# A change to a kernel

A Trainium2 kernel in Tile. Each change is traced through the code before it is run; then its result is given, and at the end why.

## The inputs

From the reference program:

~~~python
D_MODEL = 1024
BATCH = 1
SEQ = 512
DEPTH = 2
GRID_W = 64
CTX_LEN = 256
FOUR_GROUPS = 4
FOUR_GC = D_MODEL // 8
FOUR_WIDTH = FOUR_GROUPS * FOUR_GC
NA_HEADS = 8
NA_HEAD_DIM = D_MODEL // 16
NA_WIDTH = NA_HEADS * NA_HEAD_DIM
NA_WIN_ROWS = 8
NA_WIN_COLS = 16
POOL_SIZES = (2, 4, 8, 16)
POOL_GC = D_MODEL // len(POOL_SIZES)
MLP_HIDDEN = 4 * D_MODEL
N_MOD = 6
RMS_EPS = 1e-6
N_EVEN = (DEPTH + 1) // 2
N_ODD = DEPTH // 2
DEPTH_2 = 1
MEM_LEN = 256
HEAD_DIM = 64
NSA_HEADS = D_MODEL // 128
NSA_KV_HEADS = NSA_HEADS // 4
NSA_GROUP = NSA_HEADS // NSA_KV_HEADS
NSA_WIDTH = NSA_HEADS * HEAD_DIM
NSA_KV_WIDTH = NSA_KV_HEADS * HEAD_DIM
CMP_BLOCK = 32
CMP_STRIDE = 16
CMP_HIDDEN = 2 * HEAD_DIM
SLC_BLOCK = 64
N_SELECT = 8
WINDOW = 256
NSA_QBLOCK = SLC_BLOCK
GLA_HEADS = 4
GLA_DK = 64
GLA_DV = 128
GLA_KEY_WIDTH = GLA_HEADS * GLA_DK
GLA_VAL_WIDTH = GLA_HEADS * GLA_DV
GLA_GATE_RANK = 16
GLA_TAU = 16.0
GLA_CHUNK = 64
XATTN_HEADS = 4
XATTN_HEAD_DIM = 128
def setup_inputs(seed=0):
    out = dict(first_inputs(seed))
    for name, value in second_inputs(seed + 1).items():
        if name != "x":
            out[name + "_2"] = value
    return out
def setup_inputs(seed=0):
    import zlib
    import numpy as np
    out = dict(_drawn_inputs(seed))
    spreads = {}
    factors = {'norm1_g': 5.687,
     'q_norm_g': 8.0,
     'k_norm_g': 8.0,
     'rpb': 8.0,
     'ln_mix_g_2': 7.952,
     'nsa_gate_b_2': 8.0,
     'cmp_pos_k_2': 8.0,
     'cmp_w1_k_2': 6.755,
     'cmp_w2_k_2': 6.883,
     'cmp_pos_v_2': 7.015,
     'gla_b_alpha_2': 4.514,
     'gla_norm_g_2': 8.0,
     'ln_x_g_2': 8.0,
     'ln_mem_g_2': 8.0,
     'ln_ffn_g_2': 20.102,
     'conv_b_2': 26.399,
     'ln_final_g_2': 7.958}
    for name, (base, spread) in spreads.items():
        noise = np.random.default_rng([zlib.crc32(name.encode()), seed]).standard_normal(out[name].shape)
        drawn = base * np.exp(spread * noise) if base else spread * noise
        out[name] = __import__('jax').numpy.asarray(drawn.astype(out[name].dtype))
    for name, factor in factors.items():
        out[name] = (out[name] * factor).astype(out[name].dtype)
    return out
~~~

## The kernel

This version passes the check below. Parts that the changes do not touch are left out, as marked.

~~~python
import numpy as np
import concourse.bass as bass
import concourse.bacc as bacc
import concourse.tile as tile
from concourse import mybir
from concourse.bass_utils import run_bass_kernel_spmd
F32 = mybir.dt.float32
F32R = mybir.dt.float32r
I32 = mybir.dt.int32
AF = mybir.ActivationFunctionType
OP = mybir.AluOpType
AX = mybir.AxisListType
P = 128
T = 512
D = 1024
KT = D // P
EPS = 1e-6
MASKED = -1e30
PAGES = 54
# ... lines 20 to 25 stand in the diff
def _chunks(w, width):
    k, n = w.shape
    return np.ascontiguousarray(
        w.reshape(k // P, P, n // width, width).transpose(2, 1, 0, 3)).reshape(n // width, P, -1)
class _Vec:
    def __init__(self):
        self.at, self.n = {}, 0
    def add(self, name, n):
        self.at[name] = (self.n, n)
# ... lines 35 to 45 left out
    half = np.arange(P) // 64
# ... lines 47 to 59 left out
    for j, first, n in ((1, 0, 3), (0, 0, 2), (3, 2, 2)):
# ... lines 61 to 80 left out
    reset = np.ones((P, T), f)
# ... lines 82 to 90 left out
def _layout(x, c, ctx, c_ctx, w_mod, b_mod, norm1_g, norm2_g, w_in_even, w_four, q_norm_g, k_norm_g,
# ... lines 92 to 117 left out
    at = np.cumsum([0, 512, 768, 24, 256, 256, 512, 512, 16, 2048])
    qa, kv, ga, qb, kb, vb, rb, al, mg = [w[:, at[i]:at[i + 1]] for i in range(9)]
    order = [0, 4, 1, 5, 2, 6, 3, 7]
    qa = qa.reshape(D, 8, 64)[:, order].reshape(D, 512)
    kc, vc, ks, vs, kw, vw = [kv[:, i * P:(i + 1) * P] for i in range(6)]
    merge = mg.reshape(D, 2, KT, P).transpose(0, 2, 1, 3).reshape(D, 2048)
    qk = [m[:, i * P:(i + 1) * P] for i in range(2) for m in (qb, kb)]
    a["w_in2"] = _chunks(cat([kc, vc, ks, kw, qa] + qk + [rb, merge], axis=1), 256)
    tm = [cat([vs, vw, ga, al, vb[:, :P]], axis=1), vb[:, P:]]
    for i, m in enumerate(tm):
        n = m.shape[1]
        a[f"w_tm{i}"] = m.reshape(2, 4, P, n).transpose(0, 2, 1, 3).reshape(2, P, 4 * n)
    a["gate_b"] = nsa_gate_b_2
    for s, w1, w2 in (("k", cmp_w1_k_2, cmp_w2_k_2), ("v", cmp_w1_v_2, cmp_w2_v_2)):
        a["cmp_w1" + s] = w1[0].reshape(2, 16, 64, P).transpose(0, 2, 1, 3).reshape(P, 2048)
        a["cmp_w2" + s] = w2[0]
    a["w_alpha2"] = gla_w_alpha2_2[0]
    bn = w_branch_nsa_2[0].reshape(8, 64, D)[order].reshape(512, D)
    a["w_branch"] = _chunks(cat([bn, w_branch_gla_2[0]], axis=0), 256)
    a["w_out2"] = _chunks(w_out_2[0], 256)
    a["w_xq"] = _chunks(w_xq_2[0], 256)
    a["w_xkv"] = _chunks(w_xkv_2[0], 256)
    a["w_xo"] = _chunks(w_xo_2[0], 512)
    up = w_up_2[0].reshape(D, 2, 22, P).transpose(0, 2, 1, 3).reshape(D, 5632)
# ... lines 142 to 161 left out
    put("q_scale", np.concatenate([np.tile(0.125 / slopes[:4], (64, 1)), np.tile(0.125 / slopes[4:], (64, 1))]))
    a["vec"] = vec
    return {n: np.ascontiguousarray(m) for n, m in a.items()}
class Fill:
    def __init__(self, *gens):
        self.gens = list(gens)
    def add(self, *gens):
        self.gens += gens
    def pump(self, cost):
        while cost > 0 and self.gens:
            c = next(self.gens[0], None)
            if c is None:
                self.gens.pop(0)
            else:
                cost -= c
class Kernel:
# ... lines 178 to 182 left out
        self.wpool = pool("weights")
        self.pages = pool("pages")
        self.small = pool("small")
        self.psum = pool("psum", space=bass.MemoryType.PSUM)
        self.dram = pool("dram", space=bass.MemoryType.DRAM)
        self.stop = stop
    def name(self, s):
        self.count += 1
# ... lines 191 to 198 stand in the diff
        return self.psum.tile([P, 512], F32, tag=s, bufs=BANKS[s], name=self.name("ps" + s))
    def tiny(self, n, s=None):
        tag, bufs = (s, 1) if s else ("ty", 40)
        return self.small.tile([P, n], F32, tag=tag, bufs=bufs, name=self.name(s or "ty"))
    def v(self, name, i=0, n=1):
        s = VEC.at[name][0] + i
        return self.vec[:, s:s + n]
    def load(self, src, n):
        raw = self.wpool.tile([P, 2048], F32, tag="raw", bufs=3, name=self.name("raw"))
# ... lines 208 to 213 left out
        hi = self.wpool.tile([P, 2048], F32R, tag="hi", bufs=2, name=self.name("whi"))
# ... lines 215 to 219 left out
    def weights(self, src, k, width):
        n = k * width
        hi, lo = self.split(self.load(src, n), n)
        return tuple(w[:, :n].rearrange("p (k c) -> p k c", k=k) for w in (hi, lo))
    def mm3(self, ps, a, b, first, last):
        mm = self.nc.tensor.matmul
        mm(ps, a[0], b[0], start=first, stop=False)
        mm(ps, a[0], b[1], start=False, stop=False)
        mm(ps, a[1], b[0], start=False, stop=last)
    def dense(self, w, acts, evac, width=256, n0=0, tokens=512, banks="mm", together=False):
        k = len(acts)
        tiles = range(width // P)
        ps = {}
        order = [(n, i) for i in range(k) for n in tiles] if together else [(n, i) for n in tiles for i in range(k)]
        for n, i in order:
            if i == 0:
                ps[n] = self.ps(banks)
            cut = lambda x: x[:, i, n * P:(n + 1) * P]
            self.mm3(ps[n][:, :tokens], (cut(w[0]), cut(w[1])), acts[i], i == 0, i == k - 1)
            if i == k - 1:
                evac(n0 + n, ps[n])
            yield 0.66 * tokens / 512
# ... lines 242 to 254 stand in the diff
        shape = src.shape
        hi = hi if hi is not None else self.page("hi", F32R)[:, :shape[-1]]
        lo = lo if lo is not None else self.page("lo", F32R)[:, :shape[-1]]
        nc.scalar.copy(hi, src)
        nc.vector.tensor_tensor(lo, src, hi.bitcast(F32), OP.subtract)
        return hi, lo
    def rsqrt(self, ps, n, scale):
        nc = self.nc
        x, y, t = self.tiny(n), self.tiny(n), self.tiny(n)
        nc.vector.tensor_scalar(x, ps, scale, EPS, OP.mult, OP.add)
        nc.vector.tensor_scalar(y.bitcast(I32), x.bitcast(I32), -0.5, 1597463007.0, OP.mult, OP.add)
        for s in (1.0, 0.25, 1.0 / 16):
            nc.vector.tensor_tensor(t, y, y, OP.mult)
            nc.vector.scalar_tensor_tensor(t, t, s, x, OP.mult, OP.mult)
            nc.vector.scalar_tensor_tensor(y, t, -3.0, y, OP.add, OP.mult)
        nc.vector.tensor_scalar(y, y, -0.125, None, OP.mult)
        return y
# ... lines 272 to 276 left out
        nc.scalar.activation(y, y, AF.Exp, scale=-0.5)
# ... lines 278 to 296 left out
    def rstd_tokens(self, sums, tokens, tables=False):
        ps = self.ps()
        n = tokens // P
# ... lines 300 to 307 stand in the diff
        return ps
    def norm(self, sums, keep=True, tables=False):
        r = self.rstd_tokens(sums, 512, tables)
        ps = self.spread(r, 512)
        if not keep:
            return r, ps
        row = self.page("row")
# ... lines 315 to 318 left out
        for _ in range(n // 2):
# ... lines 320 to 322 left out
    def modulated(self, h, row, gain, shift, dst=None):
# ... lines 324 to 326 left out
        hi, lo = dst or (self.page("uh", F32R), self.page("ul", F32R))
        nc.scalar.activation(hi, t, AF.Identity, bias=shift)
# ... lines 329 to 332 left out
        hi, lo = self.page("uh", F32R), self.page("ul", F32R)
        nc.scalar.activation(hi, h, AF.Copy, scale=gain)
        nc.vector.scalar_tensor_tensor(lo, h, gain, hi.bitcast(F32), OP.mult, OP.subtract)
        return hi, lo
    def wide_rsqrt(self, ms, n):
        nc = self.nc
        y, t = self.work("wy")[:, :n], self.work("wt")[:, :n]
        nc.scalar.activation(y, ms, AF.Ln, bias=self.eps)
        nc.scalar.activation(y, y, AF.Exp, scale=-0.5)
        nc.scalar.square(t, y)
        nc.vector.scalar_tensor_tensor(t, ms, EPS, t, OP.add, OP.mult)
        nc.vector.scalar_tensor_tensor(y, t, -3.0, y, OP.add, OP.mult)
        return y
# ... lines 346 to 350 left out
        sm = self.const.tile([P, 256], F32, name="ksmall")
        nc.sync.dma_start(sm, self.a["k_small"])
        self.ident, self.block = sm[:, :P], sm[:, P:]
        self.ones = self.const.tile([P, 1], F32, name="ones")
        nc.vector.memset(self.ones, 1.0)
        self.ones_e = self.const.tile([P, P], F32, name="ones_e")
# ... lines 357 to 366 left out
        both = self.v("c", 0, 16)
        nc.scalar.activation(e, both, AF.Exp, scale=-1.0)
# ... lines 369 to 402 left out
        for _ in range(n):
# ... lines 404 to 419 left out
        rows = []
# ... lines 421 to 426 left out
    def mod_direct(self, g):
        nc = self.nc
        rows = [self.ps(), self.ps()]
        for kq in range(4):
            raw = self.load(self.a["w_mod_b"][4 * g + kq], 2048).rearrange("p (k c) -> p k c", k=2)
            for k in range(2):
# ... lines 433 to 438 stand in the diff
        line = self.dram.tile([1024], F32, tag="line", bufs=4, name=self.name("line"))
        for h, ps in enumerate(rows):
            row = self.work("mrow")
            nc.scalar.copy(row[0:1, :], ps[0:1, :])
            nc.gpsimd.dma_start(line[h * 512:(h + 1) * 512].rearrange("(o c) -> o c", o=1), row[0:1, :])
        got = self.tiny(8)
# ... lines 445 to 481 left out
        row, crow = got["row"], got["crow"]
# ... lines 483 to 486 left out
        vals = [self.page("val") for _ in range(4)]
        cvals = [self.page("cval") for _ in range(2)]
        for cc in range(2):
# ... lines 490 to 509 left out
        def first(i):
            self.go(projs[i])
            pairs[i]["pv"] = self.ps("v")
        units = []
# ... lines 514 to 517 left out
        fill = Fill(projs[1], self.some(four, 16), projs[2], self.some(four, 16), projs[3], four)
# ... lines 519 to 525 left out
        def evac(n, ps):
            nc.vector.scalar_tensor_tensor(x[n], ps, self.mv(0, 2, n), x[n], OP.mult, OP.add)
            self.square_into(sums, x[n])
        for cc in range(4):
# ... lines 530 to 533 left out
        for _ in range(n):
# ... lines 535 to 542 left out
        for cc in range(2):
# ... lines 544 to 548 left out
            ps = self.ps("mm")
# ... lines 550 to 556 left out
                ps = self.ps("mm")
# ... lines 558 to 564 left out
            ps = self.ps("mm")
# ... lines 566 to 578 left out
            ms = self.ps("mm")
# ... lines 580 to 589 left out
        for hh in range(2):
# ... lines 591 to 595 left out
            ps = self.ps("mm")
# ... lines 597 to 605 left out
    def transposed(self, parts):
        nc = self.nc
        out = []
        for s in range(0, len(parts), 4):
            some = parts[s:s + 4]
            ps = self.ps("t")
            for e, src in enumerate(some):
                n = src.shape[-1]
                nc.tensor.transpose(ps[:n, e * P:(e + 1) * P], src, self.ident)
            sb = self.work("pt")
            m = sum(src.shape[-1] == P for src in some) * P
            if m:
                nc.scalar.copy(sb[:, :m], ps[:, :m])
            if m < len(some) * P:
                k = some[-1].shape[-1]
                nc.vector.tensor_copy(sb[:k, m:m + P], ps[:k, m:m + P])
            out += [sb[:src.shape[-1], e * P:(e + 1) * P] for e, src in enumerate(some)]
        return out
    def weigh(self, dsts, weights, vals):
        for e in range(max(len(v) for v in vals)):
            for dst, ws, vs in zip(dsts, weights, vals):
                if e < len(vs):
                    self.nc.tensor.matmul(dst, vs[e], ws[e], start=e == 0, stop=e == len(vs) - 1)
    def na_unit(self, i, j, hh, pair, vals, cvals, y, first):
        nc = self.nc
        h = 2 * i + hh
        rows = slice(64 * hh, 64 * hh + 64)
        k0, n = ((0, 2), (0, 3), (1, 3), (2, 2))[j]
        w = n * P
        st = {}
# ... lines 636 to 644 left out
        def soft():
            sw, sc = st["s"]
            pw, pc = self.work("pw"), self.work("pc")
            b = pair["b", hh]
            bias = (b[1][:, :256], b[0][:, :384], b[0][:, :384], b[1][:, 256:])[j]
            m = self.tiny(4)
            nc.vector.tensor_tensor_reduce(pw[:, :w], sw[:, :w], bias, 1.0, -3e38, OP.add, OP.max, m[:, 0:1])
            nc.vector.reduce_max(m[:, 1:2], sc, AX.X)
            nm, r = self.tiny(1), self.tiny(1)
# ... lines 654 to 659 stand in the diff
            nc.vector.tensor_scalar(pc[:, :256], pc[:, :256], r, None, OP.mult)
            st["p"] = [pw[:, e * P:(e + 1) * P] for e in range(n)] + [pc[:, :P], pc[:, P:256]]
        def turn():
            pair["t", j, hh] = self.transposed(st["p"])
        def out():
            pv = pair["pv"]
            vs = [vals[k0 + e] for e in range(n)] + cvals
            self.weigh([pv[64 * k:64 * k + 64, j * P:(j + 1) * P] for k in range(2)],
                       [pair["t", j, k] for k in range(2)],
# ... lines 669 to 679 stand in the diff
        for g in range(4):
            hid = [None] * 8
            def act(n, ps):
                r, q = self.work("relu"), self.work("rsq")
# ... lines 684 to 711 left out
    def layer1_mixer(self, h, sums):
        nc = self.nc
        ip = self.tiny(64, "ip")
# ... lines 715 to 736 stand in the diff
                else:
                    s = m // 2
                    eng.tensor_tensor(nxt[:, first + s:end - s], cur[:, first:end - 2 * s],
# ... lines 740 to 762 stand in the diff
                    cut = lambda t: t[:, 2 * g + k, n * P:(n + 1) * P]
                    self.mm3(ps, (cut(w[0]), cut(w[1])), pooled[2 * g + k], k == 0, k == 1)
# ... lines 765 to 767 left out
        self.dump("hm1", h)
        return sums
    def memory_inputs(self):
# ... lines 771 to 776 left out
        acts = self.halves(KT)
        for i, (hi, lo) in enumerate(acts):
            g = self.v("ln_mem", i)
            nc.scalar.activation(hi, mx[i], AF.Copy, scale=g)
            nc.vector.scalar_tensor_tensor(lo, mx[i], g, hi.bitcast(F32), OP.mult, OP.subtract)
        r = self.rstd_tokens(self.squares(mx), 256, tables=True)
        ps = self.spread(r, 256)
        row = self.page("mrow")
        nc.scalar.copy(row[:, :256], ps[:, :256])
# ... lines 786 to 805 stand in the diff
                             k == 0, k == KT - 1)
                nc.scalar.activation(self.mem_v[j][:, cc * 256:(cc + 1) * 256], ps[:, :256], AF.Copy,
                                     scale=rs[:, j:j + 1])
    def mixer2(self, x, sums):
        nc = self.nc
        xa = [self.gained(x[i], self.v("ln_mix", i)) for i in range(KT)]
# ... lines 812 to 818 stand in the diff
        self.fetch(kb[0], self.a["k_nsa"][:, :512])
        self.fetch(kb[1][:, :439], self.a["k_nsa"][:, 512:951])
        b_slc, b_win, b_cmp = kb[0], kb[1][:, :384], kb[1][:, 384:439]
        feats = {}
        def keep(name):
            def evac(n, ps):
                t = self.page(name)
                nc.vector.tensor_tensor(t, ps, row, OP.mult)
                feats[name, n] = t
            return evac
# ... lines 829 to 855 stand in the diff
        gates = self.tiny(96, "gates")
        for j in range(4):
            g = gates[:, 24 * j:24 * j + 24]
# ... lines 859 to 893 stand in the diff
                        cut = lambda t: t[:, 4 * b + k, n * P:(n + 1) * P]
                        self.mm3(ps, (cut(wb[0]), cut(wb[1])), acts[k], k == 0, k == 3)
                    nc.vector.scalar_tensor_tensor(ts[b], ts[b], 1.0, ps, OP.add, OP.mult)
                nc.vector.tensor_tensor(ts[0], ts[0], ts[1], OP.add)
                mix[o] = self.hilo(ts[0])
# ... lines 899 to 903 left out
        def evac(n, ps):
            nc.vector.scalar_tensor_tensor(x[n], ps, 0.5, x[n], OP.mult, OP.add)
            self.square_into(sums, x[n])
        for cc in range(4):
# ... lines 908 to 910 left out
    def gelu2(self, x, ps):
        nc = self.nc
        t = self.work("ge")[:ps.shape[0], :ps.shape[1]]
        nc.scalar.copy(x, ps)
        nc.scalar.square(t, ps)
        nc.vector.tensor_scalar(t, t, 0.044715, 1.0, OP.mult, OP.add)
# ... lines 917 to 933 stand in the diff
            ps = self.ps()
            for j in range(16):
# ... lines 936 to 941 stand in the diff
            nc.scalar.copy(g[:, :62], ps[:, :62])
            ps = self.ps()
            dst = self.small.tile([P, 128], F32, tag="cmp" + s, bufs=1, name=self.name("cmp"))
            for hd in range(2):
                gh = g[:, hd * 31:hd * 31 + 31]
                if s == "k":
                    nc.tensor.matmul(ps[hd * 64:hd * 64 + 64, :31], w2[:, :64], gh, start=True, stop=True)
                else:
                    nc.tensor.matmul(ps[:31, hd * 64:hd * 64 + 64], gh, w2[:, :64], start=True, stop=True)
            if s == "k":
                nc.scalar.activation(dst[:, :31], ps[:, :31], AF.Copy, scale=0.5)
# ... lines 953 to 960 stand in the diff
        rows = slice(64 * kv, 64 * kv + 64)
        ns = (j + 1) * P
        nw = min(3, j + 1) * P
# ... lines 964 to 971 stand in the diff
            nc.tensor.matmul(s2[:, :nw], qj, feats["k", 1][rows, k0 * P:k0 * P + nw], start=True, stop=True)
            nc.tensor.matmul(s2[:, 384:415], qj, kcmp[rows, :31], start=True, stop=True)
            st["s"] = s1, s2
        def soft():
            s1, s2 = st["s"]
            p1, p2 = self.work("p1"), self.work("p2")
            b_slc, b_win, b_cmp = biases
            m, e = self.tiny(3), self.tiny(3)
            parts = ((p1[:, :ns], s1[:, :ns], b_slc[:, 512 - ns:]),
                     (p2[:, :nw], s2[:, :nw], b_win[:, 384 - nw:]),
                     (p2[:, 384:415], s2[:, 384:415], b_cmp[:, 24 - 8 * j:55 - 8 * j]))
            for b, (p, s, bias) in enumerate(parts):
                nc.vector.tensor_tensor_reduce(p, s, bias, slope, -1e20, OP.add, OP.max, m[:, b:b + 1])
# ... lines 985 to 990 stand in the diff
            c = self.tiny(3)
            nc.vector.tensor_tensor(c[:, 0:2], e[:, 0:2], gj[:, 1:3], OP.mult)
            nc.vector.tensor_tensor(c[:, 2:3], e[:, 2:3], gj[:, 0:1], OP.mult)
            for b, (p, _, _) in enumerate(parts):
                nc.vector.tensor_scalar(p, p, c[:, b:b + 1], None, OP.mult)
# ... lines 996 to 1014 stand in the diff
        w2 = self.work("wa2")
        self.fetch(w2[:16, :256], self.a["w_alpha2"])
# ... lines 1017 to 1047 stand in the diff
                                OP.subtract)
# ... lines 1049 to 1068 stand in the diff
                nc.tensor.matmul(ps[:, cut], k[rows, cut], q[rows, cut], start=True, stop=True)
            t = self.page("att")
# ... lines 1071 to 1106 stand in the diff
                for c in (2 * m, 2 * m + 1):
# ... lines 1108 to 1125 stand in the diff
        _, row = self.norm(sums)
        o = [None] * 4
        qs = [None] * 4
# ... lines 1129 to 1134 left out
        turns = {}
        units = [self.cross_unit(h, j, qs, o, turns, projs) for h in range(4) for j in range(4)]
# ... lines 1137 to 1139 left out
        def evac(n, ps):
            nc.vector.tensor_tensor(x[n], ps, x[n], OP.add)
            self.square_into(sums, x[n])
        for cc in range(2):
# ... lines 1144 to 1148 left out
        st = {}
# ... lines 1150 to 1177 left out
        xa = [self.gained(x[i], self.v("ln_ffn", i)) for i in range(KT)]
        _, row = self.norm(sums)
        sums, outs = [], []
        for g, (first, n) in enumerate(((0, 8), (8, 8), (16, 6))):
# ... lines 1182 to 1204 left out
            def evac(o, ps):
                nc.vector.tensor_tensor(x[o], ps, x[o], OP.add)
                if g == 2:
                    self.square_into(sums, x[o])
                    t = self.page("out")
                    nc.scalar.activation(t, x[o], AF.Copy, scale=self.v("ln_final", o))
                    outs.append(t)
# ... lines 1212 to 1217 left out
        _, row = self.norm(sums, keep=False)
# ... lines 1219 to 1221 left out
    def dump(self, name, tiles):
        if self.dbg:
            self.dbg(self, name, tiles)
# ... lines 1225 to 1250 left out
~~~

## The check

Each version is built for the chip and then run in the instruction-level simulator with its race detector on. The run must end, and the outputs must be finite and agree with the reference within bounds. A version can fail by a data race, a semaphore race, a deadlock, NaN or inf, wrong values, a read of memory that it has not written, or a refusal by the build. The simulator fills memory that was never written with NaN and refuses most reads of bytes that still belong to an earlier tile. Tile gives a tile its slot at its first write; tiles of one tag take their slots in the order in which the code first writes them, while other ready work may be reordered; a deadlock over slots is found when the kernel is built.

## Change 1, to the kernel above

~~~diff
--- before.py
+++ after.py
@@ -20,6 +20,8 @@
 WIDE = 528
 BANKS = {"mm": 2, "s": 3, "t": 2, "v": 1}
 WORK = 15
+EARLY = 4
+FILL2 = 3.5
 PERM = (np.arange(64)[:, None] + 64 * np.arange(8)[None, :]).reshape(-1)
 def _cols(v):
     return np.ascontiguousarray(v.reshape(-1, P).T)
@@ -191,8 +193,9 @@
         return f"{s}_{self.count}"
     def page(self, s, dtype=F32):
         return self.pages.tile([P, WIDE], dtype, tag="pg", bufs=PAGES, name=self.name(s))[:, :512]
-    def wide(self, s, dtype=F32):
-        return self.pages.tile([P, WIDE], dtype, tag="wk", bufs=WORK, name=self.name(s))
+    def wide(self, s, dtype=F32, page=False):
+        tag, bufs = ("pg", PAGES) if page else ("wk", WORK)
+        return self.pages.tile([P, WIDE], dtype, tag=tag, bufs=bufs, name=self.name(s))
     def work(self, s, dtype=F32):
         return self.wide(s, dtype)[:, :512]
     def ps(self, s="s"):
@@ -242,13 +245,14 @@
     def go(self, gen):
         for _ in gen:
             pass
-    def attend(self, units, fill, cost):
+    def attend(self, units, fill, cost, side=iter(())):
         deep = max(len(u) for u in units)
         for t in range(len(units) + deep - 1):
             for s in reversed(range(deep)):
                 u = t - s
                 if 0 <= u < len(units) and s < len(units[u]) and units[u][s]:
                     units[u][s]()
+            next(side, None)
             fill.pump(cost)
     def hilo(self, src, hi=None, lo=None):
         nc = self.nc
@@ -300,8 +304,8 @@
         for j in range(n):
             self.nc.tensor.matmul(ps[:, j:j + 1], sums[0][:, j * P:(j + 1) * P], self.ones, start=True, stop=True)
         return (self.rsqrt_act if tables else self.rsqrt)(ps[:, :n], n, 1.0 / D)
-    def spread(self, r, tokens):
-        ps = self.ps()
+    def spread(self, r, tokens, bank="s"):
+        ps = self.ps(bank)
         for j in range(tokens // P):
             self.nc.tensor.matmul(ps[:, j * P:(j + 1) * P], r[:, j:j + 1].to_broadcast([P, P]), self.ident,
                                   start=True, stop=True)
@@ -433,6 +437,7 @@
                 for h in range(2):
                     nc.tensor.matmul(rows[h][0:1, :], self.silu[:, 2 * kq + k, 0:1], raw[:, k, h * 512:(h + 1) * 512],
                                      start=kq == 0 and k == 0, stop=kq == 3 and k == 1)
+                    yield 0.86
         self.mod_columns(g, rows)
     def mod_columns(self, g, rows):
         nc = self.nc
@@ -654,6 +659,9 @@
             nc.vector.tensor_scalar(nm, m[:, 0:1], m[:, 1:2], -1.0, OP.max, OP.mult)
             nc.scalar.activation(pc[:, :256], sc, AF.Exp, bias=nm, accum_out=m[:, 3:4])
             nc.scalar.activation(pw[:, :w], pw[:, :w], AF.Exp, bias=nm, accum_out=m[:, 2:3])
+            st["e"] = m, r, pw, pc
+        def scale():
+            m, r, pw, pc = st["e"]
             nc.vector.tensor_tensor(r, m[:, 2:3], m[:, 3:4], OP.add)
             nc.vector.reciprocal(r, r)
             nc.vector.tensor_scalar(pw[:, :w], pw[:, :w], r, None, OP.mult)
@@ -669,11 +677,14 @@
                        [[v[:, (2 * i + k) * 64:(2 * i + k + 1) * 64] for v in vs] for k in range(2)])
             if j == 3:
                 y[4 + i] = self.hilo(pv)
-        return [scores, soft, None, turn, out if hh else None]
+        return [scores, soft, scale, turn, out if hh else None]
     def mlp(self, l, h, sums, to_natural=False):
         nc = self.nc
         _, row = self.norm(sums, keep=False, tables=True)
-        self.mod_direct((3, 9)[l])
+        if l == 0:
+            self.go(self.mod_direct(3))
+        else:
+            self.memory_values()
         sums = []
         u = [self.modulated(h[i], row, self.gain(1, l, i), self.mv(l, 3, i)) for i in range(KT)]
         out = h
@@ -715,22 +726,25 @@
         nc.sync.dma_start(ip, self.a["k_pool"])
         ps8 = self.tiny(8, "psg")
         nc.vector.tensor_tensor(ps8, self.v("pool_scale", 0, 8), self.modv[:, 48 + 16:48 + 24], OP.mult)
+        mem = Fill(self.memory_keys(), self.mod_direct(9))
+        mem.pump(0.1)
         _, row = self.norm(sums, keep=False, tables=True)
+        mem.pump(4)
         pooled = [None] * KT
-        for i in (6, 7, 4, 5, 2, 3, 0, 1):
+        edges = self.tiny(16 * KT, "edge")
+        def start(i):
             g = i // 2
             w = (2, 4, 8, 16)[g]
             t = self.work("mt")
             nc.vector.scalar_tensor_tensor(t, h[i], self.gain(0, 1, i), row, OP.mult, OP.mult)
-            up = self.wide("up")
+            up = self.wide("up", page=g >= 2)
             nc.vector.memset(up[:, 0:8], 0.0)
             nc.vector.memset(up[:, 520:528], 0.0)
             nc.scalar.activation(up[:, 8:520], t, AF.Identity, bias=self.mv(1, 0, i))
-            u = up[:, 8:520]
             cur, m = up, 1
-            eng = nc.gpsimd if g == 3 else nc.vector
+            eng = nc.gpsimd if g >= 2 else nc.vector
             while m < w:
-                nxt = self.wide("sm")
+                nxt = self.wide("sm", page=g >= 2)
                 if m == 1:
                     eng.tensor_tensor(nxt[:, 1:528], cur[:, 0:527], cur[:, 1:528], OP.add)
                     first, end = 1, 528
@@ -740,23 +754,34 @@
                                       cur[:, first + 2 * s:end], OP.add)
                     first, end = first + s, end - s
                 cur, m = nxt, 2 * m
-            s = cur[:, 8:520]
+            return i, w, up[:, 8:520], cur[:, 8:520]
+        def end(i, w, u, s):
+            g, k = i // 2, w // 2
             po = self.work("po")
-            nc.vector.scalar_tensor_tensor(po, s, 1.0 / w, u, OP.mult, OP.subtract)
-            k = w // 2
-            edge = self.tiny(16, "edge")
+            done = nc.vector.scalar_tensor_tensor(po, s, 1.0 / w, u, OP.mult, OP.subtract).ins
+            edge = edges[:, 16 * i:16 * i + 16]
             nc.vector.tensor_tensor(edge[:, :k], s[:, :k], ip[:, 16 * g:16 * g + k], OP.mult)
+            if k > 1:
+                nc.vector.tensor_tensor(edge[:, 8:8 + k], s[:, 512 - k:], ip[:, 16 * g + 8:16 * g + 8 + k], OP.mult)
             nc.vector.tensor_tensor(po[:, :k], edge[:, :k], u[:, :k], OP.subtract)
             if k > 1:
-                nc.vector.tensor_tensor(edge[:, 8:8 + k], s[:, 512 - k:], ip[:, 16 * g + 8:16 * g + 8 + k], OP.mult)
                 nc.vector.tensor_tensor(po[:, 512 - k:], edge[:, 8:8 + k], u[:, 512 - k:], OP.subtract)
             if i in (0, 3, 5, 7):
                 self.dump(f"pool{i}", [po])
             pooled[i] = self.hilo(po)
-        self.memory()
+            return done
+        far = [start(i) for i in (6, 7)]
+        near = [start(i) for i in (4, 5)]
+        for i in (2, 3, 0, 1):
+            done = end(*start(i))
+            mem.pump(4)
+        for st in near + far:
+            with self.tc.issue_after(done):
+                done = end(*st)
+        mem.pump(1e9)
         w = self.weights(self.a["w_pool"][0], 8, 256)
         sums = []
-        for g in (2, 1, 0, 3):
+        for g in (1, 0, 2, 3):
             for n in range(2):
                 ps = self.ps()
                 for k in range(2):
@@ -786,20 +811,23 @@
         rs = self.tiny(2, "memr")
         nc.vector.tensor_copy(rs, r)
         self.mem = acts, row, rs
-    def memory(self):
-        nc = self.nc
-        acts, row, rs = self.mem
+    def memory_keys(self):
+        nc = self.nc
+        acts, row, _ = self.mem
         self.mem_k = [self.page("memk"), self.page("memk")]
-        self.mem_v = [self.page("memv"), self.page("memv")]
         def key(n, ps):
             nc.vector.tensor_tensor(self.mem_k[n // 2][:, (n % 2) * 256:(n % 2) * 256 + 256], ps[:, :256],
                                     row[:, :256], OP.mult)
         for cc in range(2):
-            self.go(self.dense(self.weights(self.a["w_xkv"][cc], KT, 256), acts, key, n0=2 * cc, tokens=256))
+            yield from self.dense(self.weights(self.a["w_xkv"][cc], KT, 256), acts, key, n0=2 * cc, tokens=256)
+    def memory_values(self):
+        nc = self.nc
+        acts, _, rs = self.mem
+        self.mem_v = [self.page("memv"), self.page("memv")]
         for cc in range(2):
             w = self.weights(self.a["w_xkv"][2 + cc], KT, 256)
             for j in range(2):
-                ps = self.ps()
+                ps = self.ps("mm")
                 for k in range(KT):
                     cut = lambda t: t[:, j * P:(j + 1) * P]
                     self.mm3(ps[:, :256], (cut(acts[k][0]), cut(acts[k][1])), (w[0][:, k], w[1][:, k]),
@@ -812,7 +840,7 @@
         r, row = self.norm(sums, tables=True)
         kept = self.dram.tile([KT, P, T], F32, name="kept")
         for i in range(KT):
-            nc.gpsimd.dma_start(kept[i], x[i])
+            nc.scalar.dma_start(kept[i], x[i])
         rs = self.tiny(4, "rs4")
         nc.vector.tensor_copy(rs, r)
         kb = [self.page("kb"), self.page("kb")]
@@ -829,27 +857,34 @@
         def w_in2(i):
             return self.weights(self.a["w_in2"][i], KT, 256)
         self.go(self.dense(w_in2(0), xa, keep("c"), together=True))
-        kcmp, vcmp = self.compress(feats["c", 0], feats["c", 1])
-        self.dump("kcmp", [kcmp[:, :31]])
+        cmps = []
+        compress = self.compress(feats["c", 0], feats["c", 1], cmps)
+        next(compress)
         tm = [[self.page("tm") for _ in range(4)] for _ in range(2)]
-        for half, n in ((0, 424), (1, 384)):
+        def token_major(half, n, bank):
             ws = [self.weights(self.a[f"w_tm{half}"][s], 4, n) for s in range(2)]
             for j in range(4):
-                ps = self.ps()
+                ps = self.ps(bank)
                 for k in range(KT):
                     w = ws[k // 4]
                     cut = lambda t: t[:, j * P:(j + 1) * P]
                     self.mm3(ps[:, :n], (cut(xa[k][0]), cut(xa[k][1])), (w[0][:, k % 4], w[1][:, k % 4]),
                              k == 0, k == KT - 1)
+                    yield 0.5
                 nc.scalar.activation(tm[half][j][:, :n], ps[:, :n], AF.Copy, scale=rs[:, j:j + 1])
+        self.go(token_major(0, 424, "s"))
+        decays = self.gla_decays(tm)
+        next(compress)
         self.go(self.dense(w_in2(1), xa, keep("k")))
-        qs = []
+        next(compress)
+        kcmp, vcmp = cmps
+        self.dump("kcmp", [kcmp[:, :31]])
+        qs = {}
         def keep_q(n, ps):
-            t = self.page("q")
-            nc.vector.scalar_tensor_tensor(t, ps, self.v("q_scale", n), row, OP.mult, OP.mult)
-            qs.append(t)
-        for cc in range(2):
-            self.go(self.dense(w_in2(2 + cc), xa, keep_q, n0=2 * cc))
+            qs[n] = self.page("q")
+            nc.vector.scalar_tensor_tensor(qs[n], ps, self.v("q_scale", n), row, OP.mult, OP.mult)
+        self.go(self.dense(w_in2(2), xa, keep_q))
+        late_q = self.dense(w_in2(3), xa, keep_q, n0=2)
         gb = self.tiny(24, "gb")
         src = self.a["gate_b"]
         nc.sync.dma_start(gb, bass.AP(tensor=src.tensor, offset=src.offset, ap=[[0, P], [1, 24]]))
@@ -859,35 +894,50 @@
             nc.vector.tensor_tensor(g, tm[0][j][:, 256:280], gb, OP.add)
         nc.scalar.activation(gates, gates, AF.Tanh, scale=0.5)
         nc.vector.tensor_scalar(gates, gates, 0.5, 0.5, OP.mult, OP.add)
-        o_nsa = [self.page("on") for _ in range(4)]
-        o_gla = []
-        units = []
-        for j in range(4):
-            turn = {}
-            for i in range(4):
-                for kv in range(2):
-                    units.append(self.nsa_unit(j, i, kv, turn, qs, feats, kcmp, vcmp, tm[0], (b_slc, b_win, b_cmp),
-                                               gates, o_nsa))
-        fill = Fill(self.gla(o_gla, w_in2, xa, row, tm))
-        self.attend(units, fill, 2.0)
+        o_nsa, o_gla = [None] * 4, [None] * 4
+        turns = {}
+        def first(i):
+            if i == 2:
+                self.go(late_q)
+        units = [self.nsa_unit(j, i, kv, turns, qs, feats, kcmp, vcmp, tm[0], (b_slc, b_win, b_cmp), gates, o_nsa,
+                               first)
+                 for i in range(4) for j in range(4) for kv in range(2)]
+        shared = {}
+        def project(what, n):
+            def evac(m, ps):
+                t = self.page("g" + what)
+                nc.vector.tensor_tensor(t, ps, row, OP.mult)
+                if what == "r":
+                    th = self.work("th")
+                    nc.scalar.activation(th, t, AF.Tanh, scale=0.5)
+                    nc.vector.scalar_tensor_tensor(t, th, 1.0, t, OP.add, OP.mult)
+                shared.setdefault((what, n), []).append(t)
+            yield from self.dense(w_in2((4 if what == "qk" else 6) + n), xa, evac)
+        gated = {}
+        def gate(o):
+            def evac(_, ps):
+                t = self.page("gt")
+                nc.vector.tensor_tensor(t, ps, row, OP.mult)
+                nc.scalar.activation(t, t, AF.Tanh, scale=0.5)
+                gated.setdefault(o, []).append(t)
+            yield from self.dense(w_in2(8 + o), xa, evac)
+        fill = Fill(late_q, project("qk", 0), token_major(1, 384, "mm"), project("r", 0), project("qk", 1),
+                    project("r", 1), *[gate(o) for o in range(EARLY)])
+        side = self.gla(o_gla, tm, decays, shared)
+        self.attend(units, fill, FILL2, side)
         fill.pump(1e9)
+        for _ in side:
+            pass
         self.dump("o_nsa", o_nsa)
         self.dump("o_gla", o_gla)
-        o_nsa = [self.hilo(t) for t in o_nsa]
-        o_gla = [self.hilo(t) for t in o_gla]
         mix = [None] * KT
         for cc in range(4):
             wb = self.weights(self.a["w_branch"][cc], KT, 256)
             for n in range(2):
                 o = 2 * cc + n
-                ts = []
-                def gate(_, ps):
-                    t = self.work("gt")
-                    nc.vector.tensor_tensor(t, ps, row, OP.mult)
-                    nc.scalar.activation(t, t, AF.Tanh, scale=0.5)
-                    ts.append(t)
-                self.go(self.dense(w_in2(8 + o), xa, gate))
-                us = []
+                if o not in gated:
+                    self.go(gate(o))
+                ts = gated[o]
                 for b, acts in enumerate((o_nsa, o_gla)):
                     ps = self.ps()
                     for k in range(4):
@@ -917,17 +967,22 @@
         nc.vector.tensor_tensor(t, t, x, OP.mult)
         nc.scalar.activation(t, t, AF.Tanh, scale=0.7978845608028654)
         nc.vector.scalar_tensor_tensor(x, t, 1.0, x, OP.add, OP.mult)
-    def compress(self, kc, vc):
-        nc = self.nc
-        res = []
-        for s, src in (("k", kc), ("v", vc)):
-            z = self.wpool.tile([P, 2048], F32, tag="raw", bufs=3, name=self.name("z"))[:, :992]
+    def compress(self, kc, vc, res):
+        nc = self.nc
+        names = "kv"
+        zs, w1s, w2s, gs = [], [], [], []
+        both = self.wpool.tile([P, 2048], F32, tag="raw", bufs=3, name=self.name("z"))
+        for at, s, src in zip((0, 992), names, (kc, vc)):
+            z = both[:, at:at + 992]
             for hd in range(2):
                 rows = slice(hd * 64, hd * 64 + 64)
                 nc.gpsimd.dma_start(z[0:64, hd * 496:hd * 496 + 496], src[rows, :496])
                 nc.gpsimd.dma_start(z[64:128, hd * 496:hd * 496 + 496], src[rows, 16:512])
             z = z.rearrange("p (n j) -> p n j", j=16)
-            nc.vector.tensor_tensor(z, z, self.v("pos_" + s, 0, 16)[:, None, :].to_broadcast([P, 62, 16]), OP.add)
+            nc.gpsimd.tensor_tensor(z, z, self.v("pos_" + s, 0, 16)[:, None, :].to_broadcast([P, 62, 16]), OP.add)
+            zs.append(z)
+        yield
+        for s, z in zip(names, zs):
             w1 = self.load(self.a["cmp_w1" + s], 2048).rearrange("p (j m) -> p j m", j=16)
             w2 = self.work("cw2")
             self.fetch(w2[:, :64], self.a["cmp_w2" + s])
@@ -936,6 +991,10 @@
                 nc.tensor.matmul(ps[:62, :P], z[:, :, j], w1[:, j], start=j == 0, stop=j == 15)
             g = self.work("cg")
             self.gelu2(g[:62, :P], ps[:62, :P])
+            gs.append(g)
+            w2s.append(w2)
+        yield
+        for s, w2, g in zip(names, w2s, gs):
             ps = self.ps()
             nc.tensor.transpose(ps[:, :62], g[:62, :P], self.ident[:62, :62])
             g = self.work("cgt")
@@ -953,8 +1012,8 @@
             else:
                 nc.scalar.activation(dst[:31, :], ps[:31, :128], AF.Copy, scale=0.5)
             res.append(dst)
-        return res
-    def nsa_unit(self, j, i, kv, turns, qs, feats, kcmp, vcmp, tm, biases, gates, o_nsa):
+        yield
+    def nsa_unit(self, j, i, kv, turns, qs, feats, kcmp, vcmp, tm, biases, gates, o_nsa, first):
         nc = self.nc
         h = 4 * kv + i
         slope = 2.0 ** -(h + 1)
@@ -964,8 +1023,9 @@
         k0 = j + 1 - nw // P
         st = {}
         def scores():
-            if i == 0 and kv == 0:
-                turns["pv"] = self.ps("v")
+            if j == 0 and kv == 0:
+                first(i)
+                turns["pv", i] = self.ps("v")
             qj = qs[i][rows, j * P:(j + 1) * P]
             s1, s2 = self.ps("s"), self.ps("s")
             nc.tensor.matmul(s1[:, :ns], qj, feats["k", 0][rows, :ns], start=True, stop=True)
@@ -985,6 +1045,9 @@
             nc.vector.tensor_scalar(m, m, -1.0, None, OP.mult)
             for b, (p, _, _) in enumerate(parts):
                 nc.scalar.activation(p, p, AF.Exp, bias=m[:, b:b + 1], accum_out=e[:, b:b + 1])
+            st["e"] = parts, e, p1, p2
+        def scale():
+            parts, e, p1, p2 = st["e"]
             nc.vector.tensor_scalar(e, e, 1e-30, None, OP.max)
             nc.vector.reciprocal(e, e)
             gj = gates[:, 24 * j + 3 * h:24 * j + 3 * h + 3]
@@ -996,19 +1059,18 @@
             st["p"] = ([p1[:, k * P:(k + 1) * P] for k in range(j + 1)]
                        + [p2[:, k * P:(k + 1) * P] for k in range(nw // P)] + [p2[:, 384:415]])
         def turn():
-            turns[i, kv] = self.transposed(st["p"])
+            turns[j, kv] = self.transposed(st["p"])
         def out():
-            pv = turns["pv"]
+            pv = turns["pv", i]
             vals = [[tm[k][:, g * 64:g * 64 + 64] for k in range(j + 1)]
                     + [tm[k0 + k][:, P + g * 64:P + g * 64 + 64] for k in range(nw // P)]
                     + [vcmp[:31, g * 64:g * 64 + 64]] for g in range(2)]
-            self.weigh([pv[64 * g:64 * g + 64, i * P:(i + 1) * P] for g in range(2)],
-                       [turns[i, g] for g in range(2)], vals)
-            if i == 3:
-                for t in range(4):
-                    nc.scalar.copy(o_nsa[t][:, j * P:(j + 1) * P], pv[:, t * P:(t + 1) * P])
-        return [scores, soft, None, turn, out if kv else None]
-    def gla(self, out, w_in2, xa, row, tm):
+            self.weigh([pv[64 * g:64 * g + 64, j * P:(j + 1) * P] for g in range(2)],
+                       [turns[j, g] for g in range(2)], vals)
+            if j == 3:
+                o_nsa[i] = self.hilo(pv)
+        return [scores, soft, scale, turn, out if kv else None]
+    def gla_decays(self, tm):
         nc = self.nc
         reset = self.page("kg")
         self.fetch(reset, self.a["k_gla"][:, P:])
@@ -1017,31 +1079,32 @@
         ps = self.ps()
         for j in range(4):
             nc.tensor.transpose(ps[:16, j * P:(j + 1) * P], tm[0][j][:, 280:296], self.ident)
-        al = self.page("al")
+        al = self.work("al")
         nc.scalar.copy(al[:16, :], ps[:16, :])
+        out = []
         for n in range(2):
-            yield from self.gla_pair(out, n, w_in2, xa, row, tm, reset, w2, al)
-    def gla_pair(self, out, n, w_in2, xa, row, tm, reset, w2, al):
+            ps = self.ps()
+            nc.tensor.matmul(ps, w2[:16, n * P:(n + 1) * P], al[:16, :], start=True, stop=True)
+            z, e, b = self.work("gz"), self.work("ge"), self.page("gb")
+            nc.scalar.activation(z, ps, AF.Identity, bias=self.v("b_alpha", n))
+            nc.scalar.activation(e, z, AF.Abs)
+            nc.scalar.activation(e, e, AF.Exp, scale=-1.0)
+            nc.scalar.activation(e, e, AF.Ln, bias=self.ones)
+            nc.vector.scalar_tensor_tensor(z, z, 0.0, e, OP.min, OP.subtract)
+            nc.vector.tensor_tensor_scan(b, reset, z, 0.0, OP.mult, OP.add)
+            out.append(b)
+        return out
+    def gla(self, out, tm, decays, shared):
+        for n in range(2):
+            while len(shared.get(("qk", n), ())) < 2:
+                yield
+            yield from self.gla_pair(out, n, tm, decays[n], shared)
+    def gla_pair(self, out, n, tm, b, shared):
         nc = self.nc
         def val(m, h, rows=slice(0, P)):
             return tm[0][m][rows, 296:424] if h == 0 else tm[1][m][rows, (h - 1) * P:h * P]
-        qk = []
-        def keep(_, ps):
-            t = self.page("gqk")
-            nc.vector.tensor_tensor(t, ps, row, OP.mult)
-            qk.append(t)
-        yield from self.dense(w_in2(4 + n), xa, keep)
-        q, k = qk
-        ps = self.ps()
-        nc.tensor.matmul(ps, w2[:16, n * P:(n + 1) * P], al[:16, :], start=True, stop=True)
+        q, k = shared["qk", n]
         z, e = self.work("gz"), self.work("ge")
-        nc.scalar.activation(z, ps, AF.Identity, bias=self.v("b_alpha", n))
-        nc.scalar.activation(e, z, AF.Abs)
-        nc.scalar.activation(e, e, AF.Exp, scale=-1.0)
-        nc.scalar.activation(e, e, AF.Ln, bias=self.ones)
-        nc.vector.scalar_tensor_tensor(z, z, 0.0, e, OP.min, OP.subtract)
-        b = self.work("gb")
-        nc.vector.tensor_tensor_scan(b, reset, z, 0.0, OP.mult, OP.add)
         b3 = b.rearrange("p (c t) -> p c t", t=64)
         last = b3[:, :, 63:64]
         nc.vector.tensor_tensor(z.rearrange("p (c t) -> p c t", t=64), last.to_broadcast([P, 8, 64]), b3,
@@ -1049,20 +1112,22 @@
         decay = self.tiny(8, "dec")
         nc.scalar.activation(decay, b3[:, :, 63], AF.Exp, scale=1.0 / 16)
         nc.scalar.activation(z, z, AF.Exp, scale=1.0 / 16)
-        nc.vector.tensor_tensor(z, k, z, OP.mult)
         nc.scalar.activation(e, b, AF.Exp, scale=-1.0 / 16)
         nc.scalar.activation(b, b, AF.Exp, scale=1.0 / 16)
+        yield
+        nc.vector.tensor_tensor(z, k, z, OP.mult)
         nc.vector.tensor_tensor(k, k, e, OP.mult)
         nc.vector.scalar_tensor_tensor(q, q, 0.125, b, OP.mult, OP.mult)
-        ps = self.ps()
+        yield
+        ps = self.ps("mm")
         for m in range(4):
             nc.tensor.transpose(ps[:, m * P:(m + 1) * P], z[:, m * P:(m + 1) * P], self.ident)
         ktok = self.page("ktok")
         nc.scalar.copy(ktok, ps)
-        yield 1.3
+        yield
         att = []
         for hh in range(2):
-            ps = self.ps()
+            ps = self.ps("mm")
             rows = slice(64 * hh, 64 * hh + 64)
             for m in range(4):
                 cut = slice(m * P, (m + 1) * P)
@@ -1071,36 +1136,33 @@
             nc.vector.tensor_tensor(t.rearrange("p (b i) -> p b i", b=4), ps.rearrange("p (b i) -> p b i", b=4),
                                     self.glamask[:, None, :].to_broadcast([P, 4, P]), OP.mult)
             att.append(t)
-            yield 0.9
+            yield
+        while len(shared.get(("r", n), ())) < 2:
+            yield
         st = [self.page("st"), self.page("st")]
         def state(c):
             return st[c // 4][:, (c % 4) * P:(c % 4 + 1) * P]
-        incs = [self.ps(), self.ps()]
-        def inc(c):
-            return incs[c % 2][:, (c // 2) * P:(c // 2 + 1) * P]
-        for c in range(7):
-            m, rows = c // 2, slice(64 * (c % 2), 64 * (c % 2) + 64)
-            for hh in range(2):
-                nc.tensor.matmul(inc(c)[64 * hh:64 * hh + 64], ktok[rows, m * P + 64 * hh:m * P + 64 * hh + 64],
-                                 val(m, 2 * n + hh, rows), start=True, stop=True)
-                yield 0.22
-        for c in range(7):
-            if c == 0:
-                nc.vector.tensor_copy(state(c), inc(c))
-            else:
-                nc.vector.scalar_tensor_tensor(state(c), state(c - 1), decay[:, c:c + 1], inc(c), OP.mult, OP.add)
-        srs = []
-        def keep_r(_, ps):
-            t, th = self.page("r"), self.work("th")
-            nc.vector.tensor_tensor(t, ps, row, OP.mult)
-            nc.scalar.activation(th, t, AF.Tanh, scale=0.5)
-            nc.vector.scalar_tensor_tensor(t, th, 1.0, t, OP.add, OP.mult)
-            srs.append(t)
-        yield from self.dense(w_in2(6 + n), xa, keep_r)
+        for odd in range(2):
+            ps = self.ps("mm")
+            inc = lambda c: ps[:, (c // 2) * P:(c // 2 + 1) * P]
+            for c in range(odd, 7, 2):
+                m, rows = c // 2, slice(64 * odd, 64 * odd + 64)
+                for hh in range(2):
+                    nc.tensor.matmul(inc(c)[64 * hh:64 * hh + 64], ktok[rows, m * P + 64 * hh:m * P + 64 * hh + 64],
+                                     val(m, 2 * n + hh, rows), start=True, stop=True)
+            if not odd:
+                for t in range(2):
+                    nc.scalar.copy(st[t].rearrange("p (m o i) -> p m o i", o=2, i=P)[:, :, 0],
+                                   ps[:, t * 2 * P:(t + 1) * 2 * P].rearrange("p (m i) -> p m i", i=P))
+                yield
+        for c in range(1, 7):
+            nc.vector.scalar_tensor_tensor(state(c), state(c - 1), decay[:, c:c + 1], inc(c) if c % 2 else state(c),
+                                           OP.mult, OP.add)
+        yield
         for hh in range(2):
             h = 2 * n + hh
             rows = slice(64 * hh, 64 * hh + 64)
-            ps = self.ps()
+            ps = self.ps("mm")
             for m in range(4):
                 a = att[hh][:, m * P:(m + 1) * P]
                 nc.tensor.matmul(ps[:, m * P:(m + 1) * P], val(m, h), a, start=True, stop=False)
@@ -1108,18 +1170,21 @@
                     if c:
                         nc.tensor.matmul(ps[:, c * 64:(c + 1) * 64], state(c - 1)[rows],
                                          q[rows, c * 64:(c + 1) * 64], start=False, stop=c % 2 == 1)
-                yield 1.0
             o, sq = self.page("go"), self.work("gsq")
             nc.scalar.copy(o, ps)
-            nc.scalar.square(sq, o)
-            ms = self.ps()
-            nc.tensor.matmul(ms, self.ones_e, sq, start=True, stop=True)
-            rr = self.wide_rsqrt(ms, 512)
-            nc.vector.tensor_scalar(o, o, self.v("gla_g"), -0.25, OP.mult, OP.mult)
-            nc.vector.tensor_tensor(o, o, rr, OP.mult)
-            nc.vector.tensor_tensor(o, o, srs[hh], OP.mult)
-            out.append(o)
-            yield 0.9
+            nc.scalar.square(sq, ps)
+            yield
+            ps = self.ps("mm")
+            for j in range(4):
+                nc.tensor.matmul(ps[:, j:j + 1], sq[:, j * P:(j + 1) * P], self.ones, start=True, stop=True)
+            r = self.rsqrt(ps[:, :4], 4, 1.0 / P)
+            sr = shared["r", n][hh]
+            nc.vector.scalar_tensor_tensor(o, o, 0.5, sr, OP.mult, OP.mult)
+            yield
+            ps = self.spread(r, 512, "mm")
+            nc.vector.scalar_tensor_tensor(o, o, self.v("gla_g"), ps, OP.mult, OP.mult)
+            out[h] = self.hilo(o)
+            yield
     def cross(self, x, sums):
         nc = self.nc
         xa = [self.gained(x[i], self.v("ln_x", i)) for i in range(KT)]
~~~

### Trace

1. Hunks in order.
- Constants `EARLY = 4`, `FILL2 = 3.5`.
- `wide(page=)`: tag "pg" (54 slots) or "wk" (15).
- `attend`: one `next(side)` per tick before `fill.pump`.
- `spread(bank=)`: PSUM tag selectable.
- `mod_direct`: becomes a generator, holds two "s" tiles over yields.
- `na_unit`, `nsa_unit`: new stage `scale`.
- `mlp`: `mod_direct(3)` or `memory_values()`.
- `layer1_mixer`: `mem` fill, `start`/`end` split, `edges` (128 columns), `issue_after`.
- `memory_keys`/`memory_values`: tag "mm".
- `kept` store moves to the scalar queue.
- `mixer2`: staged `compress`, `token_major`, new unit order, `fill`, `side`.
- `compress`: one "raw" tile `both`, GpSimd add.
- `gla_decays`, `gla`, `gla_pair`: "mm" banks, new state chain, new norm.

2. `layer1_mixer`. `memory_keys` yields 0.33 × 64 = 21.1. Pumps before the last: 0.1 + 4 + 4×4 = 20.1 plus overshoots below 0.33 each, at most about 22. `mod_direct` therefore starts at the last pump at the earliest. `row` is an "s" tile (`keep=False`), read last in `start(1)`; then `rows` takes two "s" tiles, three at most. `edges[:, 16*i:16*i+16]` ends at 128. In `end`, each edge part is written before its subtract. The GpSimd chain works partition to same partition on SBUF pages, legal. `mod_direct(9)` finishes in `mem.pump(1e9)`, before `mlp(1)` reads `mv(1, 5, n)`.

3. `compress`. `both` uses columns 0..991 and 992..1983 of 2048. It holds one of three "raw" slots until stage two; loads for `w_tm0` and `w1` rotate through the other two. `w2s`, `gs` are four "wk" tiles over a yield. Three `next` calls match three yields, and `cmps` is full after the third. `gla_decays` reads `tm[0][j][:, 280:296]`, written by `token_major(0, 424, "s")` just above.

4. Fill costs. `dense` yields 0.66 sixteen times (10.56). `token_major` yields 0.5 thirty-two times. A pump of 3.5 takes yields until the cost is ≤ 0: six of 0.66 or seven of 0.5.
- t0–t1: `late_q` 12 yields. t2: 4 (0.86 left), `qk0` 2.
- t3: `qk0` to 8. t4: to 14. t5: 15, 16 (2.18 left; evac runs before the last yield), `token_major` yields 1–5.
- t6: yields 6–12. t7: 13–19. t8: 20–26. t9: 27–32, evac j=3, then `r0` yield 1.
- t10: `r0` to 7. t11: to 13. t12: to 16, `qk1` 3.
`first(2)` at unit 16 finds `late_q` spent; `qs[2]` exists since t1.

5. Side timing (side runs before the pump). `shared["qk",0]` has 2 entries after t5. t6: exps, yield. t7: multiplies. t8: `ps("mm")`, transposes, `ktok`. t9, t10: `att`. t11, t12: waiting on "r". t13: even increments. t14: odd increments and chain. `val` reads `tm[1]` from t13, written by t9. Closed.

6. "mm" slots, `BANKS["mm"] = 2`. The fill holds one open accumulation at a time; each side tile is written and read inside one segment (`ps` of the odd pass is read in the same segment's chain). Two live, fits.

7. Weight tags against the side: is there a cycle? `token_major` loads `ws` = two pairs; "hi" has `bufs=2`, so both slots are held until j=3's matmuls. In the passing version the same held. The next `weights` call (`r0`) comes at t9 after all `token_major` matmuls are written, and the previous holder `qk0` ended at t5. The side uses no weights. No cycle arises. The "lo" tag is in lines left out.

8. Units. Unit u = 8i + 2j + kv; `turn` at u+3, `out` at u+4 for odd u. `turns[j,0]` (u−1) is written at u+2, `turns[j,1]` at u+3; the next overwrite of key (j,0) is at u+10. The "v" tag has one slot: `turns["pv",1]` is made at t8, but first written by `out` of unit 9 at t13; `hilo(pv)` for i=0 is unit 7's `out` at t11. Columns j·128 for j=0..3 on both partition halves are all written before `hilo`. `weigh` groups sit in different quadrant pairs.

9. "s" slots: `scores` takes two of three per tick; `soft` of the previous unit is written first in the tick (`reversed`) and is the only reader of s1, s2 in `nsa_unit`. The side no longer uses "s".

10. "wk" slots, 15. At tick t, after `out`: p1, p2 live from `soft` (u+1) to `turn` (u+3). `transposed` parts: j=3 has 4+3+1 = 8 parts, 2 "pt"; j=0 has 3, one; j=1 has 5, two; j=2 has 7, two. At an out tick, before `out`: 4 pt, plus p tiles of two units and after `turn` frees one pair. Peak on a non-out tick: 2 pt (kv0) held, `turn` of kv1 needs 2 more while its 2 p live, another 2 p in `scale`, then `soft` 2: about 4 + 4 = 8. Side adds z, e (t6–t8) or `sq`, fill adds `th`. About 11 of 15. `w2` "wa2" ends in `gla_decays`.

11. State chain. Even c = 0,2,4,6 fill `ps` columns 0..511, both halves. The copy puts inc(0), inc(2) at `st[0]` columns 0 and 256, that is state(0), state(2); inc(4), inc(6) go to state(4), state(6). Odd c = 1,3,5 write columns 0..383, and only those are read. state(7) is never read: the output loop reads state(c−1), c ≤ 7. Row tiles 0 and 64 go to separate tiles. Recurrence as before.

12. GLA norm values. Old: `wide_rsqrt` returns −2/rms, times −0.25 gives 0.5/rms, times `sr` = 2·silu. New: `rsqrt` of sum/128 + EPS, times 0.5·`sr`, times `gla_g`. Equal if `ones_e` is 1/128 (left out). `rsqrt` tiny tiles ("ty", 40 slots): `r` lives one tick. `e` in `scale` lives one tick more.

13. "pg" slots, 54, can they run out? Held through attend: xa 16, row 1, kb 2, feats k 2, tm 8, `mem_k`/`mem_v` 4 = 33; x is spilled to `kept`, its pages presumably free (lines left out). Varying, around t14: qs 3, decays 1–2, q/k 2–4, ktok 1, att 2, st 2, r 2, `o_nsa[0]` 2: 33 + 17 = 50. Later: gates start after `r1` (about t18) and finish near t29, 8 pages. Pair 1 starts about t21. At t27–t29: qs 1, `o_nsa` 6, `o_gla` 4, gates 8, pair 1 q 1, att 2, st 2, r 2, go 1: 33 + 27 = 60 as written order. The excess must wait for frees: kb, feats k, q, tm[0] (9) free only at the end of the units. Gates wait for pages, holding "mm" banks that pair 1 needs; `o_nsa[3]` and `o_gla[2..3]` are written after the gates in tag order. Units need no new page until `hilo` at t35 (and t27). Recount at t27: base 33, q 1, `o_nsa` 4+2, `o_gla` 4, pair 1 with ktok about 9, gates 6–7: near 59. Whether `mrow`, `mem` acts and x pages are free, and whether x lives in "pg", is not printed.

14. Weighing. Steps 2–12 close: values match, PSUM tags fit, reads follow writes. The open point is step 13: the count in write order passes 54 near t27–t29. The `o_nsa[2]` `hilo` at t27 queues in tag order; `pv` for i=3 needs it, and the pages that would free (kb, k, tm, q3) need units that wait behind stalled vector work and that "v" slot. The likely first failure is a slot deadlock found at build; a pass remains possible if the scheduler frees enough pages by reordering.

Verdict before the run: it deadlocks (chance of passing: 36 in 100).

### Result

The version deadlocked.

~~~text
DeadlockException: Deadlock detected!
Tile whi_2173_11404 (needed by I-11406, InstTensorCopy from kernel.py::220) is waiting for a slot of tag 'hi' of pool 'weights' (bufs=2); all of that tag's slots are held by whi_2047_10796, whi_2162_11330.
Tile st_2061_10845 (needed by I-10856, InstTensorCopy from kernel.py::1155) is waiting for a slot of tag 'pg' of pool 'pages' (bufs=54); all of that tag's slots are held by att_2029_10692, att_2044_10774, gqk_1851_9854, gr_1900_10088, gr_1917_10181, gt_1952_10346, gt_1966_10415, gt_1985_10500, gt_2011_10621, gt_2030_10703, gt_2045_10791, hi_1808_9663, hi_1915_10162, hi_1937_10287, hi_1964_10402, k_1650_8860, k_1652_8887, kb_1596_8531, kb_1597_8532, ktok_2010_10616, lo_1809_9664, lo_1916_10163, lo_1938_10288, lo_1965_10403, memk_1129_5674, memk_1130_5675, memv_1241_6130, memv_1242_6131, q_1692_ [cut]
Tile raw_2197_11581 (needed by I-11582, InstDMACopy from kernel.py::211) is waiting for a slot of tag 'raw' of pool 'weights' (bufs=3); all of that tag's slots are held by raw_2172_11402, raw_2183_11476, raw_2186_11484.
Tile psmm_2075_10927 (needed by I-10928, InstMatmult from kernel.py::1151) is waiting for a slot of tag 'mm' of pool 'psum' (bufs=2); all of that tag's slots are held by psmm_2049_10802, psmm_2063_10847.
Tile psv_2025_10681 (needed by I-11021, InstMatmult from kernel.py::633) is waiting for a slot of tag 'v' of pool 'psum' (bufs=1); all of that tag's slots are held by psv_1893_10052.
Tile pss_2101_11058 (needed by I-11060, InstMatmult from kernel.py::1032) is waiting for a slot of tag 's' of pool 'psum' (bufs=3); all of that tag's slots are held by pss_2085_10988, pss_2086_10989, pss_2100_11057.
Tile pst_2106_11083 (needed by I-11084, InstMatmult from kernel.py::619) is waiting for a slot of tag 't' of pool 'psum' (bufs=2); all of that tag's slots are held by pst_2091_11027, pst_2093_11034.
If the tiles on a line above must be live at the same time, raise bufs= for their tag or give some of them another tag.
[cut]
~~~

## Trying a fix

Step 13 found this. The message has `st_2061` waiting on tag 'pg', bufs=54, in a holder list printed cut, with six `gt` pages visible. `EARLY = 4` set it off. A repair can lower the later peak of 60 by six pages; three fewer early gates do so.

~~~diff
--- before.py
+++ after.py
@@ -21,5 +21,5 @@
 BANKS = {"mm": 2, "s": 3, "t": 2, "v": 1}
 WORK = 15
-EARLY = 4
+EARLY = 1
 FILL2 = 3.5
 PERM = (np.arange(64)[:, None] + 64 * np.arange(8)[None, :]).reshape(-1)
~~~

With one early gate, write order holds 50 pages before `st`, 52 with both states, and reaches 54 at the t27 `hilo`, the t30 `hilo` and the second `go`. In the merge loop, `gate(7)` makes at most 53. The "mm" and "hi" counts stay at two. There is no spare page at the peak, and an error past the build may have been hidden, but the staging and interleaving remain. Chance of passing: 80 in 100.

The patched version passed the check.

The run confirms that fewer early gates end the slot deadlock; `EARLY = 1` alone was tested. The ticks and page totals of the forecast were not measured, and the patched version was not run on a chip. One of those totals is wrong by the printed code: in pair 1 the second `go` is written at t31, after `scores` of unit 31, which is the last reader of `qs[3]` and of both `feats["k", ...]` pages, so it makes at most 51 pages and not 54. The patch cures the fault for the check. It gives up three of the four gates that ran beside `attend`, which now run in the merge loop. Moving the `hilo` splits after `attend` is another place to mend.

## Why change 1 failed

The limit is the code's `bufs=PAGES`: when 54 "pg" tiles are live, the next one in write order waits for a slot. The build deadlocks if every slot that could be freed depends on the waiting tile or on a later tile of the tag. Before the change nothing wrote a gate beside `attend`; gates used `self.work("gt")` in the merge loop, under another tag. Each attention result also kept one page there, and was split by `hilo` only after `attend`.

On a chip. The build stops while the instructions are being ordered, so no program exists and nothing reaches a chip.

The trace in hindsight. Step 13 decided it, and the chain through "v" in step 14 agrees with the message. Its parts add to 60, but they are not all live at t27–t29: counted in write order, the first `go` page of pair 1 comes at t28, when seven gate pages are written, and 60 is reached at t30, with the `hilo` of the third `o_gla`. The failing build did not get that far. Steps 13 and 14 put the first overrun near t27–t29, one tick or more too late: at t26 54 pages are held, six of them gates, and the first `st` page of pair 1 is the 55th, which is the tile that the message names. Step 14's doubt is settled: reordering did not free enough pages. Steps 7, 12 and 13 rested in part on left-out lines (the "lo" tag, `ones_e`, the x pages).

Step 2 is false in a count: `memory_keys` makes two `dense` calls of 16 yields, so 0.33 × 32 = 10.56, and `mod_direct` starts in the pump after `end` for i=3. `row` is then still to be read by `start(0)` and `start(1)`, but with the two `rows` tiles that makes three "s" tiles, so the step's limit of three holds. The patched version passed with that part unchanged.

To carry over. When a change moves a `hilo` split or early work into an interleaved loop, count the live tiles of the shared pool tag at the tick where the most streams overlap, and compare with `bufs`. Then ask whether the readers that would free slots depend on the waiting tile or on one later in that tag's write order; if they do not, the tile only waits. After a repair, count on past the tile that the message names, since a later tick can need more.
